# A change to a kernel

A Trainium2 kernel in raw Bass. Each change is traced through the code before it is run; then its result is given, and at the end why.

## The inputs

From the reference program:

~~~python
D_MODEL = 1024
BATCH = 1
SEQ = 256
DEPTH = 2
F32 = jnp.float32
EPS = 1e-6
MEM_LEN = 256
MAX_POS_OFFSET = 1024
SSM_WIDTH = 512
SSM_GROUP = 16
SSM_GROUPS = SSM_WIDTH // SSM_GROUP
SSM_STATE = 64
DT_MIN = 1e-3
DT_MAX = 1e-1
ATT_HEAD_DIM = 64
ATT_SLOTS = 4
DIL_PAIRS = ((128, 1), (512, 4), (2048, 16))
N_DIL = len(DIL_PAIRS)
ATT_HEADS = ATT_SLOTS * N_DIL
ATT_WIDTH = ATT_HEADS * ATT_HEAD_DIM
ATT_OUT = ATT_SLOTS * ATT_HEAD_DIM
BLOCK = 128
ROPE_THETA = 10000.0
X_HEADS = 4
X_HEAD_DIM = 128
X_WIDTH = X_HEADS * X_HEAD_DIM
N_BRANCH = 3
IN_COLS = SSM_WIDTH + 3 * ATT_WIDTH + X_WIDTH + N_BRANCH * D_MODEL
D_FF = 2816
N_EXPERTS = 8
TOP_K = 2
D_FF_EXPERT = 3584
N_DENSE = (DEPTH + 1) // 2
N_MOE = DEPTH // 2
kernel_name = 'hybrid_s5_dilated_memory_moe_block'
~~~

The reference program's inputs, by name, type and shape:

~~~text
x: float32 [1, 256, 1024]
mem: float32 [1, 256, 1024]
positions: int32 [1, 256]
norm_mix: float32 [2, 1024]
w_in: float32 [2, 1024, 6400]
ssm_a_re: float32 [2, 32, 64]
ssm_a_im: float32 [2, 32, 64]
ssm_log_dt: float32 [2, 32]
ssm_b_re: float32 [2, 32, 64, 16]
ssm_b_im: float32 [2, 32, 64, 16]
ssm_c_re: float32 [2, 32, 16, 64]
ssm_c_im: float32 [2, 32, 16, 64]
ssm_d: float32 [2, 512]
ssm_w_glu: float32 [2, 512, 1024]
w_ssm_out: float32 [2, 512, 1024]
att_q_norm: float32 [2, 64]
att_k_norm: float32 [2, 64]
w_att_out: float32 [2, 256, 1024]
norm_mem: float32 [2, 1024]
w_mem_kv: float32 [2, 1024, 1024]
mem_q_norm: float32 [2, 128]
mem_k_norm: float32 [2, 128]
w_mem_out: float32 [2, 512, 1024]
w_o: float32 [2, 1024, 1024]
norm_ffn: float32 [2, 1024]
ffn_w_gate: float32 [1, 1024, 2816]
ffn_w_up: float32 [1, 1024, 2816]
ffn_w_down: float32 [1, 2816, 1024]
moe_w_router: float32 [1, 1024, 8]
moe_w_gate: float32 [1, 8, 1024, 3584]
moe_w_up: float32 [1, 8, 1024, 3584]
moe_w_down: float32 [1, 8, 3584, 1024]
~~~

## The kernel

This version passes the check below. Parts that the changes do not touch are left out, as marked.

~~~python
import math
from contextlib import ExitStack
import numpy as np
import concourse.bass as bass
from concourse import mybir
F32 = mybir.dt.float32
F32R = mybir.dt.float32r
I32 = mybir.dt.int32
ALU = mybir.AluOpType
ACT = mybir.ActivationFunctionType
AX = mybir.AxisListType
P = 128
# ... lines 13 to 21 left out
def decoder_trunk(nc, x_in, mem_in, positions, norm_mix, w_in, a_re, a_im, log_dt, b_re, b_im,
# ... lines 23 to 28 left out
    C = SEQ // P
# ... lines 30 to 33 left out
    SSM = GROUPS * GCH
    KS = SSM // P
# ... lines 36 to 38 left out
    HD = g_q.shape[1]
    SLOTS = w_att_out.shape[1] // HD
    DIL = (1, 4, 16)
    SPAN = 128
    NG = len(DIL)
    HEADS = NG * SLOTS
    AW = HEADS * HD
    XD = g_mq.shape[1]
    XW = w_mem_kv.shape[2] // 2
    XH = XW // XD
    Q0, K0, V0, MQ0, GATE0 = SSM, SSM + AW, SSM + 2 * AW, SSM + 3 * AW, SSM + 3 * AW + XW
# ... lines 50 to 52 left out
    assert SEQ == MEM == 2 * P and 2 * STATE == P and L == 2 and HD == 64 and XD == P
# ... lines 54 to 68 left out
    def sem(name):
        if name not in sems:
            sems[name] = ctx.enter_context(nc.semaphore(name))
        return sems[name]
    def buffers(stack):
        return lambda name, shape, dt=F32: stack.enter_context(nc.sbuf_tensor(name, shape, dt))
    with ctx:
        sb = buffers(ctx)
        ps = ctx.enter_context(nc.psum_tensor("ps", [P, 8, BANK], F32))
# ... lines 78 to 98 left out
        before = sb("before", [P, P])
        ramp_i = sb("ramp_i", [P, SEQ], I32)
        ramp = sb("ramp", [P, SEQ])
        NPAR = 3 * L * KD + L * KS + 2 * L
# ... lines 103 to 105 left out
        dsk = par[:, 3 * L * KD:3 * L * KD + L * KS].rearrange("p (l q) -> p l q", l=L)
# ... lines 107 to 115 left out
        gqk = sb("gqk", [P, L, 2, HD])
        rope = sb("rope", [P, 2, C, HD // 2])
# ... lines 118 to 122 left out
        soT_hi = renamed("soT_hi", [P, KS, SEQ], F32R)
        mem_lo = renamed("mem_lo", [P, KD, MEM], F32R)
        uT = mb("uT", [P, KS, SEQ])
        soT_lo = renamed("soT_lo", [P, KS, SEQ], F32R)
        gT = mb("gT", [P, KS, SEQ])
# ... lines 128 to 130 left out
        gT_hi = renamed("gT_hi", [P, KS, SEQ], F32R)
        bT = mb("bT", [P, NJ // 4, 2, P])
        gT_lo = renamed("gT_lo", [P, KS, SEQ], F32R)
# ... lines 134 to 136 left out
        rgain = mb("rgain", [P, 2, 2, C, HD])
        spT = mb("spT", [P, 12, NJ])
        dt16 = mb("dt16", [NJ, 2])
        rqk = mb("rqk", [P, C, 2 * HEADS])
        rqk2 = mb("rqk2", [P, C, 2 * HEADS])
# ... lines 142 to 150 left out
        invf = eb("invf", [P, HD // 2])
        ang = eb("ang", [P, C, HD // 2])
        turns = eb("turns", [P, C, HD // 2])
        eb("hole", [P, BANK - (2 * C + 1) * HD // 2])
# ... lines 155 to 173 left out
        qkT = lb("qkT", [P, 2, HEADS // 2, SEQ])
        turned = renamed("turned", [P, 2, C, AW], F32)
# ... lines 176 to 240 left out
        oatt = z[:, :, Q0:Q0 + SLOTS * HD]
# ... lines 242 to 294 left out
        SSM_COLS = 6
# ... lines 296 to 298 left out
        ATT_UNITS = C * SLOTS
# ... lines 300 to 302 left out
        assert Q0 + AW <= 3 * BANK and Q0 + 2 * AW <= 4 * BANK and MQ0 + XW <= 7 * BANK
        FILL = [(t, i) for t in range(SSM_COLS + 1, IN_FULL - 1) for i in range(2)][1:]
# ... lines 305 to 314 left out
        assert (SSM_COLS + 1) * BANK >= GATE0 and len(FILL) == UNITS + 2
        BATCHES = (("h", KD // 2), ("ssm", 1), ("b", 2), ("b2", 2), ("c", 2), ("u", KS // 2), ("qk", HEADS // 2), ("mem_qk", XH),
# ... lines 317 to 346 left out
        def _(sp):
# ... lines 348 to 363 left out
            for g, n in ((ssm_d, L * KS), (g_mq, L), (g_mk, L)):
# ... lines 365 to 443 left out
        def _(pool):
            built = sem("pool_chain")
            n = [0]
            def chain(ins):
                n[0] += 1
                ins.then_inc(built, 1)
                pool.wait_ge(built, n[0])
# ... lines 451 to 510 left out
            for i in range(HD // 2):
                nc.gpsimd.memset(invf[:, i:i + 1], float(np.float32(10000.0) ** np.float32(-i / (HD // 2))))
# ... lines 513 to 528 left out
            for l in range(L):
                for qk, g in enumerate((g_q, g_k)):
                    pool.dma_start(gqk[:, l, qk, :], g[l:l + 1, :].to_broadcast([P, HD])).then_inc(params, 16)
# ... lines 532 to 536 left out
            for l in range(L):
# ... lines 538 to 543 left out
                for v in range(NV):
# ... lines 545 to 551 left out
                    if v == 3:
                        rsqrt_mean(flat(rqk2), flat(rqk), HD, (sem("qk_squared"), l + 1), sem("qk_rs"))
# ... lines 554 to 568 left out
        def _(pe):
# ... lines 570 to 634 left out
            def mixer(l):
# ... lines 636 to 670 left out
                part(n, 1, 2, inputs_split, KT)
                if l == 0:
                    for r in range(2):
                        batch([c_raws[0][:, r, q, :] for q in range(4)])
                def scan_inputs():
                    pe.wait_ge(sem("columns_used"), acc[0])
                    for q in range(0, KS, 2):
                        batch([z[:, c, (q + i) * P:(q + i + 1) * P] for i in range(2) for c in range(C)])
                in_halves = [(t, i) for t in range(1, SSM_COLS + 2) for i in range(2)]
                def in_half(k, between=None):
                    t, i = in_halves[k]
                    part(n_in + 2 * t, i, 2, inputs_split, KT, between=between)
                def step_of(t, shape):
                    return t.rearrange(shape, m=2)
                def direct_matrix():
                    pe.wait_ge(sem("mT_zero"), l + 1)
                    if l > 0:
                        pe.wait_ge(sem("bu_used"), NV * l + 1)
                    for j in range(NJ):
                        o = 32 * (j % 4)
                        for r in range(2):
                            last = nc.tensor.matmul(ps[o:o + 32, 6, j // 4 * 32:j // 4 * 32 + 32], b_bars[l][:, r, j, :],
                                                    cT[:, j, r, :], start=r == 0, stop=r == 1, skip_group_check=True)
                    last.then_inc(sem("direct_done"), 1)
                def rotated_input(v):
                    if v == l:
                        pe.wait_ge(sem("mT_ready"), l + 1)
                    if v > 0:
                        pe.wait_ge(sem("bu_used"), NV * l + v)
                    if v >= 2:
                        pe.wait_ge(sem("y_used"), KS * l + v - 1)
                    for r in range(2):
                        col = SEQ + r * HALF
                        for late in range(2):
                            for s, j in enumerate(visit_groups(v)):
                                o = 32 * s
                                u = step_of(uT[o:o + 32, j // 4, :], "p (k m) -> p m k")
                                if late:
                                    last = nc.tensor.matmul(ps[:, 4 + s, col + 1:col + HALF], bT2[o:o + 32, j // 4, r, :],
                                                            u[:, 1, 0:HALF - 1], start=False, stop=True,
                                                            skip_group_check=True)
                                else:
                                    last = nc.tensor.matmul(ps[:, 4 + s, col:col + HALF], bT[o:o + 32, j // 4, r, :],
                                                            u[:, 0, :], start=True, stop=False, skip_group_check=True)
                    last.then_inc(sem("bu_done"), 1)
                def direct_output(v):
                    if v < NV - 1:
                        pe.wait_ge(sem("bu_used"), NV * l + v + 2)
                    nc.tensor.matmul(step_of(ps[:, 6 + v % 2, 0:SEQ], "p (k m) -> p m k")[:, 1, :], mT[:, v, :],
                                     step_of(uT[:, v, :], "p (k m) -> p m k")[:, 1, :], start=True, stop=False,
                                     skip_group_check=True)
                def state_output(v):
                    direct_output(v)
                    if v == 0:
                        pe.wait_ge(sem("second_output_ready"), l + 1)
                    pe.wait_ge(sem("states_ready"), NV * l + v + 1)
                    for m, by in enumerate((cT, cT2)):
                        for r in range(2):
                            for s, j in enumerate(visit_groups(v)):
                                y = step_of(ps[32 * s:32 * s + 32, 6 + v % 2, 0:SEQ], "p (k m) -> p m k")[:, m, :]
                                last = nc.tensor.matmul(y, by[:, j, r, :], wv[v % 2][:, s, r, :], start=False,
                                                        stop=r == 1, skip_group_check=True)
                    last.then_inc(sem("y_done"), 1)
                in_half(0, scan_inputs)
                pe.wait_ge(sem("transposed_used"), tr[0])
                if l == 0:
                    direct_matrix()
                    in_half(1)
                    rotated_input(0)
                else:
                    rotated_input(0)
                    in_half(1)
                    direct_matrix()
                for k in range(2, 2 * SSM_COLS):
                    in_half(k)
                    if k in INPUT_AFTER[l]:
                        rotated_input(INPUT_AFTER[l].index(k) + 1)
                    if k in OUTPUT_AFTER[l]:
                        state_output(OUTPUT_AFTER[l].index(k))
# ... lines 750 to 760 stand in the diff
                def scores(u):
                    if u >= ATT_UNITS:
                        c, hd = (u - ATT_UNITS) // 2, (u - ATT_UNITS) % 2 * 2
                        for i in range(2):
                            last = nc.tensor.matmul(ps[:, 4, i * MEM:(i + 1) * MEM], qmT[:, hd + i, c * P:(c + 1) * P],
                                                    kmT[:, hd + i, :], start=True, stop=True)
                        return last
                    c, s = u // SLOTS, u % SLOTS
                    nk = (c + 1) * P
                    for g in range(NG):
                        hd = g * SLOTS + s
                        o = HD * (hd % 2)
                        bank, col = 4 + g * nk // BANK, g * nk % BANK
                        last = nc.tensor.matmul(ps[:, bank, col:col + nk], qkT[o:o + HD, 0, hd // 2, c * P:(c + 1) * P],
                                                qkT[o:o + HD, 1, hd // 2, 0:nk], start=True, stop=True)
                    return last
                def blocks_of(u):
                    return 4 if u >= ATT_UNITS else NG * (u // SLOTS + 1)
                def transpose_probs(u):
                    for b in range(blocks_of(u)):
                        nc.tensor.transpose(ps[:, 6 + b // 4, b % 4 * P:(b % 4 + 1) * P],
                                            pr[:, u % 2, b * P:(b + 1) * P], ident[:])
                def weigh_values(u):
                    nb = blocks_of(u)
                    for b in range(nb):
                        if u >= ATT_UNITS:
                            hd, kc = (u - ATT_UNITS) % 2 * 2 + b // 2, b % 2
                            o, v = 2 * P + b // 2 * XD, kv[:, kc, XW + hd * XD:XW + (hd + 1) * XD]
                            first, end = kc == 0, kc == 1
                        else:
                            c, s = u // SLOTS, u % SLOTS
                            g, kc = b // (c + 1), b % (c + 1)
                            o, vo = 2 * P, V0 + (g * SLOTS + s) * HD
                            v = z[:, kc, vo:vo + HD]
                            first, end = b == 0, b == nb - 1
                        last = nc.tensor.matmul(ps[:, 5, o:o + v.shape[1]], pT[:, b * P:(b + 1) * P], v,
                                                start=first, stop=end, skip_group_check=True)
                    return last
                def narrow_rows(c, weights=None):
                    pair, width = 2 * (acc[0] % 2), COLS - IN_FULL * BANK
                    if weights is None:
                        pe.wait_ge(sem("columns_used"), acc[0] - 1)
                        weights = split_weights(n_in + LAST_IN + 2, width, 1)
                    w_hi, w_lo = weights
                    for k in range(KD):
                        if c == 0 and k == KD // 2:
                            split_half(2)
                        t = slice(c * P, (c + 1) * P)
                        last = split_product(ps[:, pair + c, 0:width], inputs_split[0][:, k, t], inputs_split[1][:, k, t],
                                             w_hi[:, k, :], w_lo[:, k, :], k == 0, k == KD - 1)
                    if c == C - 1:
                        acc[0] += 1
                        last.then_inc(sem("columns_done"), 1)
                    return weights
                for s in range(UNITS + 2):
                    if s >= 1:
                        pe.wait_ge(sem("slot_used"), (UNITS + 2) * l + s)
                    if 1 <= s <= UNITS:
                        pe.wait_ge(sem("probs_ready"), UNITS * l + s)
                    if s >= 2:
                        pe.wait_ge(sem("probsT_ready"), UNITS * l + s - 1)
                    if 1 <= s <= UNITS:
                        transpose_probs(s - 1)
                    if s >= 2:
                        last = weigh_values(s - 2)
                    if s < UNITS:
                        last = scores(s)
                    last.then_inc(sem("slot_done"), 1)
                    if s < len(FILL):
                        t, i = FILL[s]
                        if t == "glu":
                            if i == 0:
                                pe.wait_ge(sem("glu_operand_ready"), l + 1)
                            part(n_in + GLU_TILE + i, 0, 1, gTs, KS)
                        elif t == "transposes":
                            pe.wait_ge(sem("glu_done"), l + 1)
                            pe.wait_ge(sem("columns_used"), acc[0] - 1)
                            pair = 2 * (acc[0] % 2)
                            for q in range(KS):
# ... lines 840 to 846 left out
                        elif t == "out":
                            pe.wait_ge(sem("columns_used"), COL_TILES * l + SOUT_COL)
                            part(n_in + OUT_TILE, 0, 1, soT, KS)
# ... lines 850 to 858 left out
                part(n + 1, 0, 1, soT, KS)
# ... lines 860 to 873 left out
                part(n + 3, 0, 1, omT, KS)
                part(n + 4, 0, 1, omT, KS, between=lambda: block_pairs(merged, 0, KT, (sem("merged_ready"), 2 * l + 1)))
# ... lines 876 to 1102 left out
        def _(act):
            emptied = [0]
            cols = [0]
            def from_batch(moves):
                act.wait_ge(sem("transposed"), emptied[0] + 1)
                for dst, src, scale in moves(ps[:, 4 + emptied[0] % 4, :]):
                    last = nc.scalar.activation(dst, src, ACT.Copy, scale=scale)
# ... lines 1110 to 1118 left out
            def weights_high(l, count=1):
                for _ in range(count):
# ... lines 1121 to 1127 left out
                    for o in TILE_HALVES:
                        nc.scalar.activation(hi_m[:, m % 2, o], ring[:, n % R, o], ACT.Copy).then_inc(
                            sem("mixer_hi_ready"), 1)
            def take_columns(dst):
                act.wait_ge(sem("columns_done"), cols[0] + 1)
                pair = 2 * (cols[0] % 2)
                for c in range(C):
                    last = nc.scalar.activation(dst[:, c, :], ps[:, pair + c, 0:dst.shape[2]], ACT.Copy,
                                                scale=rs[:, 2 + c:3 + c])
# ... lines 1137 to 1143 left out
            def state_steps(l):
# ... lines 1145 to 1147 left out
                nc.scalar.activation(s[:, 5, :], s[:, 9, :], ACT.Sin, scale=-1.0, bias=half_pi[0:NJ, :])
# ... lines 1149 to 1158 left out
            def tables(l):
                for piece, (j0, j1) in enumerate(TABLE_PIECES):
                    act.wait_ge(sem("phase_ready"), 2 * l + piece + 1)
                    nc.scalar.activation(table(sintab, j0, j1), table(sintab, j0, j1), ACT.Sin, scale=TWO_PI)
                    nc.scalar.activation(table(costab, j0, j1), table(costab, j0, j1), ACT.Sin, scale=-TWO_PI,
                                         bias=half_pi[:]).then_inc(sem("rotation_ready"), 1)
            def mixer(l):
                if l > 0:
                    act.wait_ge(sem("x_ready"), l)
                if l == 0:
                    act.wait_ge(sem("par_transposed"), 1)
                    nc.scalar.activation(par[:], ps[:, 0, 0:NPAR], ACT.Copy).then_inc(sem("par_ready"), 1)
                    act.wait_ge(sem("par_ready"), 1)
                    for q in range(0, KD, 2):
# ... lines 1173 to 1176 left out
                        for i in range(2):
                            last = nc.scalar.activation(xT_hi[:, q + i, :], b[:, i * SEQ:(i + 1) * SEQ], ACT.Copy,
                                                        scale=gains[:, 1, 0, q + i:q + i + 1])
# ... lines 1180 to 1182 left out
                    for q in range(0, KD, 2):
                        act.wait_ge(sem("memT_low"), q // 2 + 1)
                        nc.scalar.activation(memT[:, q:q + 2, :], ps[:, 4 + q // 2 % 4, :].rearrange(
                            "p (k t) -> p k t", k=2), ACT.Copy).then_inc(sem("transposed_used"), 1)
# ... lines 1187 to 1190 left out
                    sum_squares(2, x, "x_squared", z)
                    weights_high(l)
                def input_transposed():
                    for q in range(0, KD, 2):
                        act.wait_ge(sem("transposed"), emptied[0] + 1)
                        b = ps[:, 4 + emptied[0] % 4, :]
                        for i in range(2):
                            last = nc.scalar.activation(in_hi[:, q + i, :], b[:, i * SEQ:(i + 1) * SEQ], ACT.Copy,
                                                        scale=gains[:, 0, l, q + i:q + i + 1])
                        last.then_inc(sem("input_hi_ready"), 1)
                        emptied[0] += 1
                def take_memory(half):
                    act.wait_ge(sem("mem_rs"), 1)
                    act.wait_ge(sem("columns_done"), cols[0] + 1)
                    for c in range(C):
                        last = nc.scalar.activation(kv[:, c, half * BANK:(half + 1) * BANK],
                                                    ps[:, 2 * (cols[0] % 2) + c, :], ACT.Copy, scale=rs[:, c:c + 1])
                    cols[0] += 1
                    last.then_inc(sem("columns_used"), 1)
                if l > 0:
                    input_transposed()
                    weights_high(l)
                    take_memory(0)
                    weights_high(l)
                else:
                    state_steps(l)
                    act.wait_ge(sem("mem_loaded"), 16)
                    sum_squares(0, h, "mem_squared", z)
                    weights_high(l)
                    act.wait_ge(sem("mem_squared"), 1)
                    input_transposed()
                    take_memory(0)
                    act.wait_ge(sem("transposed_used"), batches_to(l, "h"))
                    from_batch(coefficients_moves)
                    weights_high(l)
                    act.wait_ge(sem("x_loaded"), 16)
                    sum_squares(2, x, "x_squared", z)
                weights_high(l)
                take_memory(1)
                if l > 0:
                    tables(l)
                weights_high(l)
                if l == 0:
                    for dst in (bT, bT2):
                        for r in range(2):
                            from_batch(lambda b: input_matrix_moves(dst, r, b))
                act.wait_ge(sem("x_rs"), 2 * l + 1)
                take_columns(z[:, :, 0:BANK])
                if l == 0:
                    act.wait_ge(sem("zeros_ready"), 1)
                    for r in range(2):
                        from_batch(lambda b: output_matrix_moves(r, b))
                for q in range(0, KS, 2):
                    from_batch(pairs(uT, q))
                weights_high(l)
                if l == 0:
                    weights_high(l)
                def take_direct():
                    act.wait_ge(sem("direct_done"), l + 1)
                    for g in range(4):
                        rows = slice(32 * g, 32 * g + 32)
                        last = nc.scalar.activation(mT[rows, :, rows], ps[rows, 6, 0:P].rearrange("p (q c) -> p q c", q=4),
                                                    ACT.Copy)
                    last.then_inc(sem("mT_ready"), 1)
                if l == 0:
                    take_direct()
                if l == 0:
                    act.wait_ge(sem("rope_angle_ready"), 1)
                    nc.scalar.activation(rope[:, 1], ang[:], ACT.Sin)
                    nc.scalar.activation(rope[:, 0], turns[:], ACT.Sin, scale=-1.0,
                                         bias=half_pi[:]).then_inc(sem("rope_ready"), 1)
                    weights_high(l)
                    tables(l)
                def head_squares(src, o, dim, heads, sums, scrap, rows=range(C)):
                    for c in rows:
                        for hd in range(heads):
                            last = nc.scalar.activation(scrap(c, hd), src[:, c, o + hd * dim:o + (hd + 1) * dim],
                                                        ACT.Square, accum_out=sums(c, hd))
                    return last
# ... lines 1270 to 1276 stand in the diff
                        n = k // 2
                        take_columns(z[:, :, n * BANK:(n + 1) * BANK])
                    if k == 2 and l > 0:
                        take_direct()
                    if k in (2, 4, 6):
                        act.wait_ge(sem("columns_used"), cols[0])
                    if k == 3:
                        head_squares(kv, 0, XD, XH, lambda c, hd: rm[:, 1, c, hd:hd + 1],
                                     lambda c, hd: xT_hi[:, XH + hd, c * XD:(c + 1) * XD]).then_inc(sem("mk_squared"), 1)
                    if k in (4, 5):
                        qk_squares(0, k - 4)
                    if k in (6, 7):
                        last = qk_squares(1, k - 6)
                        if k == 7:
                            last.then_inc(sem("qk_squared"), 1)
                    if k == 9:
                        act.wait_ge(sem("mk_rs"), l + 1)
                        for c in range(C):
                            for hd in range(XH):
                                kk = kv[:, c, hd * XD:(hd + 1) * XD]
                                last = nc.scalar.activation(kk, kk, ACT.Copy, scale=rm2[:, 1, c, hd:hd + 1])
                        last.then_inc(sem("mk_ready"), 1)
                act.wait_ge(sem("y_used"), KS * (l + 1))
                nc.scalar.activation(flat(gT), flat(gT), ACT.Gelu_apprx_tanh).then_inc(sem("gelu_ready"), 1)
                act.wait_ge(sem("gelu_ready"), l + 1)
                nc.scalar.activation(flat(gT_hi), flat(gT), ACT.Copy).then_inc(sem("gT_hi_ready"), 1)
                take_columns(z[:, :, SSM_COLS * BANK:(SSM_COLS + 1) * BANK])
                for i in range(0, HEADS // 2, 2):
                    from_batch(pairs(qkT[:, 0], i))
                for i in range(0, XH, 2):
                    from_batch(pairs(kmT, i, lambda k: gmq[:, l, 1:2]))
                weights_high(l)
                for i in range(0, HEADS // 2, 2):
                    from_batch(pairs(qkT[:, 1], i))
                for i in range(0, XH, 2):
                    from_batch(pairs(qmT, i, lambda k: gmq[:, l, 0:1]))
                head_squares(z, MQ0, XD, XH, lambda c, hd: rm[:, 0, c, hd:hd + 1],
                             lambda c, hd: cT[:, (c * XH + hd) * 2:(c * XH + hd + 1) * 2].rearrange(
                                 "p j r c -> p (j r c)")).then_inc(sem("mq_squared"), 1)
                weights_high(l)
                for s in range(UNITS + 2):
                    if 1 <= s <= UNITS:
                        w = (4 if s > ATT_UNITS else NG * ((s - 1) // SLOTS + 1)) * P
                        act.wait_ge(sem("slot_done"), (UNITS + 2) * l + s + 1)
                        nc.scalar.activation(pT[:, 0:w], flat_banks(6, 2)[:, 0:w], ACT.Copy).then_inc(
                            sem("probsT_ready"), 1)
                    if s < ATT_UNITS:
                        w = NG * (s // SLOTS + 1) * P
                        act.wait_ge(sem("max_ready"), UNITS * l + s + 1)
                        nc.scalar.activation(pr[:, s % 2, 0:w], sc[:, s % 2, 0:w], ACT.Exp, scale=-1.0,
                                             bias=stat[:, s, 0:1], accum_out=stat[:, s, 1:2]).then_inc(
                                                 sem("probs_ready"), 1)
                    elif s < UNITS:
                        c, hd = (s - ATT_UNITS) // 2, (s - ATT_UNITS) % 2 * 2
                        act.wait_ge(sem("max_ready"), UNITS * l + s + 1)
                        for i in range(2):
                            last = nc.scalar.activation(
                                pr[:, s % 2, i * MEM:(i + 1) * MEM], ps[:, 4, i * MEM:(i + 1) * MEM], ACT.Exp,
                                scale=scale_mq[:, c, hd + i:hd + i + 1], bias=rm[:, 0, c, hd + i:hd + i + 1],
                                accum_out=rm[:, 1, c, hd + i:hd + i + 1])
                        last.then_inc(sem("probs_ready"), 1)
                    if s < AHEAD - 1:
                        weights_high(l)
                    if s < len(FILL):
                        t, i = FILL[s]
                        if t == "glu":
                            if i == 0:
                                act.wait_ge(sem("columns_done"), cols[0] + 1)
                                act.wait_ge(sem("columns_used"), cols[0])
                                pair = 2 * (cols[0] % 2)
                                nc.scalar.activation(sig, ps[:, pair:pair + 2, :], ACT.Sigmoid).then_inc(
                                    sem("columns_used"), 1)
                            cols[0] += 1
                        elif t == "transposes":
                            act.wait_ge(sem("columns_done"), cols[0] + 1)
                            pair = 2 * (cols[0] % 2)
                            nc.scalar.activation(flat(soT_hi), flat_banks(pair, 2), ACT.Copy).then_inc(
                                sem("soT_hi_ready"), 1)
                            cols[0] += 1
# ... lines 1356 to 1368 left out
                def operand_high(dst, q):
                    act.wait_ge(sem("transposed"), emptied[0] + 1)
                    b = ps[:, 4 + emptied[0] % 4, :]
                    nc.scalar.activation(dst[:, q:q + 2, :], b.rearrange("p (k t) -> p k t", k=2),
                                         ACT.Copy).then_inc(sem("xT_hi_ready"), 1)
# ... lines 1374 to 1391 left out
            def hi_part(src, src_full, m, shift, after=True, up=None):
# ... lines 1393 to 1397 left out
                nc.scalar.activation(hi[:, m % H, :], src, ACT.Copy).then_inc(sem("hi_ready"), 1)
            def dense():
# ... lines 1400 to 1403 left out
                for half in range(2):
                    act.wait_ge(sem("columns_done"), COL_TILES - 1 + half)
                    split(half, 0, False, 1)
                    for q in range(half * KT, (half + 1) * KT, 2):
                        act.wait_ge(sem("transposed"), emptied[0] + 1)
                        b = ps[:, 4 + emptied[0] % 4, :]
                        for i in range(2):
                            last = nc.scalar.activation(hT_hi[:, q + i, :], b[:, i * SEQ:(i + 1) * SEQ], ACT.Copy,
                                                        scale=gains[:, 2, 0, q + i:q + i + 1])
# ... lines 1413 to 1417 left out
                def silu(gate_done, bank=0):
                    act.wait_ge(sem("split_used"), gate_done)
                    for c in range(C):
                        o = slice(c * 256, (c + 1) * 256)
                        last = nc.scalar.activation(gate_act[:, o], ps[:, bank + c, 0:256], ACT.Silu,
                                                    scale=rs[:, 2 + c:3 + c])
                    last.then_inc(sem("silu_done"), 1)
                def act_hi(f, dst=aT_hi, bank=2):
                    act.wait_ge(sem("actT_done"), f)
                    nc.scalar.activation(dst[:, 0:BANK], ps[:, bank, :], ACT.Copy).then_inc(sem("aT_hi_ready"), 1)
# ... lines 1428 to 1443 left out
                for k in range(KD):
                    last = nc.scalar.activation(xT_hi[:, k, :], memT[:, k, :], ACT.Copy, scale=gains[:, 1, 1, k:k + 1])
                last.then_inc(sem("memory_hi_ready"), 1)
                next_batches = [0]
                def from_next_batch(moves):
                    next_batches[0] += 1
                    act.wait_ge(sem("next_batch_done"), next_batches[0])
                    for dst, src, scale in moves(ps[:, 3, :]):
                        last = nc.scalar.activation(dst, src, ACT.Copy, scale=scale)
# ... lines 1453 to 1476 left out
            def experts():
# ... lines 1478 to 1490 left out
                for c in range(C):
                    last = nc.scalar.activation(h_hi[:, c, :], x[:, c, :], ACT.Copy, scale=rs[:, 2 + c:3 + c])
                last.then_inc(sem("h_hi_ready"), 1)
                act.wait_ge(sem("logits_ready"), 1)
                for c in range(C):
                    last = nc.scalar.activation(lg[:, c, :], lg[:, c, :], ACT.Exp, scale=rs[:, 2 + c:3 + c])
                last.then_inc(sem("routes_exp"), 1)
                split(2, 0)
                def gathered_high(pair, odd, half):
                    k = slice(half * KT, (half + 1) * KT)
                    act.wait_ge(sem("xe_scaled"), 2 * pair + 1 + half)
                    nc.scalar.activation(xe_hi[:, k], xe[:, k, odd * P:(odd + 1) * P], ACT.Copy).then_inc(
                        sem("xe_hi_ready"), 1)
                def expert(pair, odd, last_one):
# ... lines 1505 to 1512 left out
                    def act_hi(a, down_done, dst=aT_hi):
                        act.wait_ge(sem("actT_done"), a)
                        act.wait_ge(sem("split_used"), down_done)
                        nc.scalar.activation(dst[:, 0:BANK], ps[:, 2, :], ACT.Copy).then_inc(sem("aT_hi_ready"), 1)
# ... lines 1517 to 1538 left out
                    if last_one:
                        rest = slice(BANK, D)
                        act.wait_ge(sem("y_half_done"), e // NE + 1)
                        nc.scalar.activation(y_hi[:, 0:BANK], ps[:, 4, :], ACT.Copy).then_inc(sem("y_half_hi_ready"), 1)
                    act.wait_ge(sem("split_used"), M + s0 + MOE_TILES)
                    nc.scalar.activation(y_hi[:, rest], flat_banks(4, 2)[:, rest], ACT.Copy).then_inc(
# ... lines 1545 to 1569 left out
        def _(dve):
# ... lines 1571 to 1573 left out
            def chain(ins):
                n[0] += 1
                ins.then_inc(done, 1)
                dve.wait_ge(done, n[0])
# ... lines 1578 to 1737 left out
                state_rates(l)
                weights_low(l)
                state_coefficients(l)
                weights_low(l)
                input_low(l)
                weights_low(l)
                state_matrices(l)
                weights_low(l)
                table_turns()
                weights_low(l)
                rotary_angles()
                table_coarse(l)
                weights_low(l)
                table_fine()
                weights_low(l)
                table_folds()
            def ssm(l):
                weights_low(l)
                for v in range(NV):
                    if v < 2:
                        dve.wait_ge(sem("rotation_ready"), 2 * l + v + 1)
                    cos, sin = costab[:, 4 * v:4 * v + 4, :], sintab[:, 4 * v:4 * v + 4, :]
                    bu = ps[:, 4:8, SEQ:2 * SEQ].rearrange("p s (r t) -> p s r t", r=2)
                    dve.wait_ge(sem("bu_done"), NV * l + v + 1)
                    V.tensor_tensor(wa[:], bu, spread(cos, 2, 2), ALU.mult)
                    last = V.tensor_tensor(wb[:], bu, spread(sin, 2, 2), ALU.mult)
                    last.then_inc(sem("bu_used"), 1)
                    weights_low(l)
                    dve.wait_ge(sem("bu_used"), NV * l + v + 1)
                    w = wv[v % 2]
                    if v >= 2:
                        dve.wait_ge(sem("y_done"), NV * l + v - 1)
                    V.tensor_tensor(w[:, :, 0, :], wa[:, :, 0, :], wb[:, :, 1, :], ALU.add)
                    chain(V.tensor_tensor(w[:, :, 1, :], wa[:, :, 1, :], wb[:, :, 0, :], ALU.subtract))
                    if v > 0:
                        dve.wait_ge(sem("states_ready"), NV * l + v)
                    if l == 0 and v > 0:
                        skip_path(l, v - 1)
                    for s, j in enumerate(visit_groups(v)):
                        for r in range(2):
                            last = V.tensor_tensor_scan(wp[:, s, r, :], spT[:, 1, j:j + 1].to_broadcast([P, HALF]),
                                                        w[:, s, r, :], 0.0, ALU.mult, ALU.add)
                    n[0] += 1
                    last.then_inc(done, 1)
                    weights_low(l)
                    if l > 0 and v > 0:
                        skip_path(l, v - 1)
                    dve.wait_ge(done, n[0])
                    V.tensor_tensor(wc[:], wp[:], spread(cos, 2, 2), ALU.mult)
                    V.tensor_tensor(wp[:], wp[:], spread(sin, 2, 2), ALU.mult).then_inc(sem("states_turned"), 1)
                if l > 0:
                    weights_low(l)
            def skip_path(l, q):
                dve.wait_ge(sem("y_done"), NV * l + q + 1)
                if q == 0:
                    dve.wait_ge(params, 16 * 2 * L)
                V.scalar_tensor_tensor(out=gT[:, q, :], in0=uT[:, q, :], scalar=dsk[:, l, q:q + 1],
                                       in1=ps[:, 6 + q % 2, 0:SEQ], op0=ALU.mult,
                                       op1=ALU.add).then_inc(sem("y_used"), 1)
            def attention_inputs(l):
                dve.wait_ge(sem("rgain_ready"), l + 1)
                dve.wait_ge(sem("states_turned"), NV * (l + 1))
                a, b = turned[:, 0], turned[:, 1]
                a_, b_ = (t.rearrange("p c (h d) -> p c h d", d=HD) for t in (a, b))
                lo_, hi_ = slice(0, HD // 2), slice(HD // 2, HD)
                def rotate(i):
                    dve.wait_ge(sem("columns_used"), COL_TILES * l + 2 + (3, 4)[i])
                    own = z[:, :, Q0 + i * AW:Q0 + (i + 1) * AW]
                    for r, t in enumerate((a, b)):
                        for c in range(C):
                            last = V.tensor_tensor(t[:, c, :].rearrange("p (h d) -> p h d", d=HD),
                                                   own[:, c, :].rearrange("p (h d) -> p h d", d=HD),
                                                   spread(rgain[:, i, r, c, :], 1, HEADS), ALU.mult)
                    chain(last)
                    dve.wait_ge(sem("qk_squared"), l + 1)
                    by_head = own.rearrange("p c (h d) -> p c h d", d=HD)
                    V.tensor_tensor(by_head[:, :, :, lo_], a_[:, :, :, lo_], b_[:, :, :, hi_], ALU.subtract)
                    return V.tensor_tensor(by_head[:, :, :, hi_], b_[:, :, :, lo_], a_[:, :, :, hi_], ALU.add)
                def norm(i):
# ... lines 1817 to 1828 stand in the diff
                weights_low(l)
            def attention(l):
                def take(u):
                    if u >= ATT_UNITS:
                        c, hd = (u - ATT_UNITS) // 2, (u - ATT_UNITS) % 2 * 2
                        chain(V.reciprocal(rm2[:, 1, c, hd:hd + 2], rm[:, 1, c, hd:hd + 2]))
                        return V.tensor_tensor(omem[:, c, hd * XD:(hd + 2) * XD].rearrange("p (h d) -> p h d", d=XD),
                                               ps[:, 5, 2 * P:BANK].rearrange("p (h d) -> p h d", d=XD),
                                               spread(rm2[:, 1, c, hd:hd + 2], 2, XD), ALU.mult)
                    c, s = u // SLOTS, u % SLOTS
                    chain(V.reciprocal(stat[:, u, 2:3], stat[:, u, 1:2]))
                    return V.tensor_scalar(oatt[:, c, s * HD:(s + 1) * HD], ps[:, 5, 2 * P:2 * P + HD],
                                           stat[:, u, 2:3], None, ALU.mult)
                if l == 0:
                    dve.wait_ge(sem("mask_ready"), 1)
                for s in range(UNITS + 2):
                    if s == GLU_AT // 2:
                        dve.wait_ge(sem("mq_rs"), l + 1)
                    dve.wait_ge(sem("slot_done"), (UNITS + 2) * l + s + 1)
                    if s >= 2:
                        last = take(s - 2)
                    if s < ATT_UNITS:
                        c = s // SLOTS
                        w = NG * (c + 1) * P
                        if s >= 2:
                            dve.wait_ge(sem("probs_ready"), UNITS * l + s - 1)
                        last = V.scalar_tensor_tensor(
                            out=sc[:, s % 2, 0:w], in0=ps[:, 4:6, :].rearrange("p b n -> p (b n)")[:, 0:w],
                            scalar=-HD ** -0.5, in1=mask[:, c * NG * P:c * NG * P + w], op0=ALU.mult, op1=ALU.subtract)
                        last.then_inc(sem("slot_used"), 1)
                        dve.wait_ge(sem("slot_used"), (UNITS + 2) * l + s + 1)
                        V.tensor_reduce(stat[:, s, 0:1], sc[:, s % 2, 0:w], AX.X, ALU.min).then_inc(sem("max_ready"), 1)
                    elif s < UNITS:
                        c, hd = (s - ATT_UNITS) // 2, (s - ATT_UNITS) % 2 * 2
                        last = V.tensor_reduce(rm2[:, 0, c, hd:hd + 2], ps[:, 4, :].rearrange("p (h m) -> p h m", m=MEM),
                                               AX.X, ALU.max)
                        last.then_inc(sem("slot_used"), 1)
                        dve.wait_ge(sem("slot_used"), (UNITS + 2) * l + s + 1)
                        V.scalar_tensor_tensor(out=rm[:, 0, c, hd:hd + 2], in0=rm2[:, 0, c, hd:hd + 2], scalar=-1.0,
                                               in1=scale_mq[:, c, hd:hd + 2], op0=ALU.mult,
                                               op1=ALU.mult).then_inc(sem("max_ready"), 1)
                    else:
                        last.then_inc(sem("slot_used"), 1)
                    if s < AHEAD:
                        weights_low(l)
                    if s == GLU_AT // 2:
                        dve.wait_ge(sem("gT_hi_ready"), l + 1)
                        V.tensor_tensor(flat(gT_lo), flat(gT), flat(gT_hi).bitcast(F32), ALU.subtract).then_inc(
                            sem("glu_operand_ready"), 1)
                    if s == GLU_AT + 2:
                        dve.wait_ge(sem("columns_used"), COL_TILES * l + VALUE_COL - 1)
                        dve.wait_ge(sem("columns_done"), COL_TILES * l + VALUE_COL)
                        pair = 2 * ((VALUE_COL - 1) % 2)
                        V.tensor_tensor(sout, ps[:, pair:pair + 2, :], sig, ALU.mult).then_inc(sem("columns_used"), 1)
                        dve.wait_ge(sem("columns_used"), COL_TILES * l + VALUE_COL)
                        V.memset(stat[:, 0, 3:4], 0.0).then_inc(sem("glu_done"), 1)
                    if s >= 1 and FILL[s - 1][0] == "transposes":
                        dve.wait_ge(sem("soT_hi_ready"), l + 1)
                        pair = 2 * ((SOUT_COL - 1) % 2)
                        V.tensor_tensor(flat(soT_lo), ps[:, pair:pair + 2, :].rearrange("p b n -> p (b n)"),
                                        flat(soT_hi).bitcast(F32), ALU.subtract).then_inc(sem("columns_used"), 1)
            cols = [0]
            def gate_of(b, half):
                return z[:, :, GATE0 + b * D + half * BANK:GATE0 + b * D + (half + 1) * BANK]
            def gated(b, half):
                dve.wait_ge(sem("columns_done"), cols[0] + 1)
                pair = 2 * (cols[0] % 2)
                g = gate_of(b, half)
                dst = merged[:, :, half * BANK:(half + 1) * BANK] if b == 0 else g
                V.tensor_tensor(dst, ps[:, pair:pair + 2, :], g, ALU.mult).then_inc(sem("columns_used"), 1)
                cols[0] += 1
            def add_branch(b, half):
                o = slice(half * BANK, (half + 1) * BANK)
                dve.wait_ge(sem("columns_used"), cols[0])
                last = V.tensor_tensor(merged[:, :, o], merged[:, :, o], gate_of(b, half), ALU.add)
                if b == 2:
                    last.then_inc(sem("merged_ready"), 1)
                else:
                    chain(last)
# ... lines 1908 to 2211 left out
~~~

## The check

Each version is built for the chip and then run in the instruction-level simulator with its race detector on. The run must end, and the outputs must be finite and agree with the reference within bounds. A version can fail by a data race, a semaphore race, a deadlock, NaN or inf, wrong values, a read of memory that it has not written, or a refusal by the build. The simulator fills memory that was never written with NaN and refuses most reads of bytes that still belong to an earlier tile.

## Change 1, to the kernel above

~~~diff
--- before.py
+++ after.py
@@ -750,11 +750,12 @@
                 def head_blocks(src, o, count, wait):
                     for i in range(0, count, 2):
                         batch([src[:, c, o + (i + d) * P:o + (i + d + 1) * P] for d in range(2) for c in range(C)], wait)
-                head_blocks(z, Q0, HEADS // 2, (sem("qk_ready"), 2 * l + 1))
+                pe.wait_ge(sem("y_used"), KS * (l + 1))
+                head_blocks(z, Q0, HEADS // 2, (sem("queries_ready"), l + 1))
                 head_blocks(kv, 0, XH, (sem("mk_ready"), l + 1))
                 all_columns = acc[0]
                 def keys_and_memory_queries():
-                    head_blocks(z, Q0 + AW, HEADS // 2, (sem("qk_ready"), 2 * l + 2))
+                    head_blocks(z, Q0 + AW, HEADS // 2, (sem("keys_ready"), l + 1))
                     head_blocks(z, MQ0, XH, (sem("columns_used"), all_columns))
                 in_half(2 * SSM_COLS, keys_and_memory_queries)
                 pe.wait_ge(sem("transposed_used"), tr[0])
@@ -1270,7 +1271,17 @@
                 def qk_squares(i, c):
                     return head_squares(z, Q0 + i * AW, HD, HEADS, lambda c, hd: rqk[:, c, i * HEADS + hd:i * HEADS + hd + 1],
                                         lambda c, hd: xT_hi[:, 3 * c + hd // 4, hd % 4 * HD:(hd % 4 + 1) * HD], (c,))
+                def norm_queries():
+                    act.wait_ge(sem("queries_turned"), l + 1)
+                    act.wait_ge(sem("qk_rs"), l + 1)
+                    for c in range(C):
+                        for hd in range(HEADS):
+                            own = z[:, c, Q0 + hd * HD:Q0 + (hd + 1) * HD]
+                            last = nc.scalar.activation(own, own, ACT.Copy, scale=rqk2[:, c, hd:hd + 1])
+                    last.then_inc(sem("queries_ready"), 1)
                 for k in range(1, 2 * SSM_COLS):
+                    if k == 2 * SSM_COLS - 1:
+                        norm_queries()
                     if l > 0 or k > 2:
                         weights_high(l)
                     if k % 2 == 0:
@@ -1817,12 +1828,12 @@
                     by_head = z[:, :, Q0 + i * AW:Q0 + (i + 1) * AW].rearrange("p c (h d) -> p c h d", d=HD)
                     dve.wait_ge(sem("qk_rs"), l + 1)
                     V.tensor_tensor(by_head, by_head, spread(rqk2[:, :, i * HEADS:(i + 1) * HEADS], 3, HD),
-                                    ALU.mult).then_inc(sem("qk_ready"), 1)
-                chain(rotate(0))
+                                    ALU.mult).then_inc(sem("keys_ready"), 1)
+                rotate(0).then_inc(sem("queries_turned"), 1)
                 if l > 0:
                     weights_low(l)
                 skip_path(l, NV - 1)
-                norm(0)
+                dve.wait_ge(sem("queries_turned"), l + 1)
                 chain(rotate(1))
                 weights_low(l)
                 norm(1)
~~~

### Trace

1. The hunks in order.
 - PE: a new `pe.wait_ge(sem("y_used"), KS * (l + 1))`; the query transposes now wait `queries_ready` at l+1. They read z and write banks 4 to 7.
 - PE: the key transposes wait `keys_ready` at l+1 in place of `qk_ready` at 2l+2.
 - ACT: new `norm_queries`, 24 in-place Copies on z columns Q0 to Q0+AW scaled by rqk2, called at k = 2·6−1 = 11 before that trip's `weights_high`.
 - DVE: norm(1) increments `keys_ready`; rotate(0) increments `queries_turned` and is no longer chained; norm(0) becomes a wait on `queries_turned`.

2. Is the new ACT instruction legal and complete? `nc.scalar.activation(own, own, ACT.Copy, scale=rqk2[:, c, hd:hd + 1])` has fp32 SBUF operands and a [P, 1] scale, the form used for kk with rm2. rqk2 is [P, 2, 24]; heads 0 to 11 of row c are the query factors that `rqk2[:, :, i * HEADS:(i + 1) * HEADS]` gave norm(0) with i = 0. Columns are 512+64·hd, first 512:576, middle (hd = 6) 896:960, last 1216:1280. The full width 768 is covered for both c, and the product is unchanged.

3. Who writes those bytes first? z queries come from column tiles n = 1 and 2 (512 to 1535). rotate(0) waits `columns_used` at 2+3 = 5, which is two memory columns plus n = 0, 1, 2, and also `qk_squared`, so ACT's squares have read z. Its last operation increments `queries_turned`, on which ACT waits. rqk2 comes from Pool's `rsqrt_mean` with `qk_rs`, on which ACT also waits at l+1. In layer 1 Pool rewrites rqk2 only after `qk_squared` reaches 2, given by ACT at k = 7 of that layer, behind ACT's reads of layer 0. The Trainium skill's page on PSUM says ScalarE and VectorE queues are strict FIFO, and the increment sits on the last producing instruction of each run. This closes.

4. Does DVE stay ordered with itself? rotate(1) overwrites `turned`, which rotate(0)'s last two operations read. skip_path(3) touches uT, gT and bank 7 between them, and `dve.wait_ge(sem("queries_turned"), l + 1)` stands before `chain(rotate(1))`. The vector page warns that program order alone does not make dependent operations safe; here a wait exists. The `n`/`done` pair both lose one step, so later chain values still match. norm(1) writes keys 1280:2048, disjoint from ACT's 512:1280.

5. Can the transposes hit banks 6 and 7 before DVE has read y? Formerly `qk_ready` came after skip_path(3) in DVE order. `queries_ready` can now come before it, since rotate(0) precedes it. The added wait asks y_used for 4 and then 8; skip_path(0..3) give four per layer. PE issued state_output(3) earlier, so `y_done` is already on its way. The wait closes the bank question and adds no cycle.

6. Can ACT's stop at k = 11 starve PE? High weight tiles are counted from T, the number needed through column tile 0. in_half(k) needs T+1+k. In both layers `take_columns(z[:, :, 0:BANK])` needs T highs issued before it. Layer 0 then issues three visible calls (two after uT, one after rope) and eight at k = 3 to 10: at least T+11. Layer 1 issues one after uT and ten at k = 1 to 10: at least T+11. So in_half(10) has its high part before norm_queries.

7. Does `queries_turned` need in_half(11)? rotate(0) needs `states_turned` 4. That needs rotated_input(3), and skip_path(2) in DVE trip v = 3, thus state_output(2). INPUT_AFTER and OUTPUT_AFTER are left out. But PE's loop must issue four outputs at k ≤ 11, one per k through `index(k)`, and bank reuse through y_used forces their order, so state_output(2) is at k ≤ 10. Its direct_output waits `bu_used` 4, so rotated_input(3) precedes it. No need of in_half(11) appears there.

8. Does DVE take the low part of tile T+12 before rotate(0)? That low part presumably waits for the high part, and would close a cycle if ACT issued that high part only after norm_queries. The body of weights_low is left out. Counting after ssm in layer 0: one call before norm(1), one after it, AHEAD in attention. ACT after k = 10: one at k = 11, two more, AHEAD−1 in attention. Both give AHEAD+2, so if both streams reach the same tile there, DVE stands before rotate(0) at ACT's count after k = 10. Layer 1 has one extra call after rotate(0), so one tile less. A second fact agrees: FILL[0] is in_half(13), needing T+14, which DVE has before attention. No cycle.

9. Could ACT write qkT while rotate(1) still uses `turned`? `renamed("turned", ...)` follows qkT with an equal 12 KiB, so the bytes may be shared; the definition of `renamed` is left out. ACT first writes qkT after take_columns of n = 6, which needs in_half(11) and so tile T+12's low part. DVE takes that low part before `chain(rotate(1))`. That gives no order behind rotate(1), with or without the removed norm(0), so a doubt remains here if the bytes are shared.

10. Remaining waits. Pool's `qk_rs` needs `qk_squared`, given at k = 7, and its v = 3 work; neither needs ACT's k = 11. ACT's later `y_used` wait needs skip_path(3), behind rotate(0), which needs nothing from norm_queries. In layer 1 the `weights_low` after rotate(0) comes after the increment, so even a wait on ACT's k = 11 there resolves. `qk_ready` has lost all printed increments and all printed waits; whether an omitted line waits on it cannot be seen. The new semaphores each have one incrementing engine, once per layer.

11. What of attention's write of oatt onto z queries? DVE's `take` follows `slot_done`, PE follows its transposes, and those follow `queries_ready`. ACT's writes are therefore finished, and the key transposes follow `keys_ready` after norm(1).

12. Weighing: no certain fault appears. The riskiest new access is ACT's in-place scaling of z between rotate(0) and the PE transposes, closed by the `queries_turned` and `queries_ready` waits; the riskiest stall is ACT before its k = 11 weights, closed by the counts of steps 6 to 8. An unseen `qk_ready` wait, or a weight count hidden in omitted lines, remains as doubt. The forecast is a pass.

Verdict before the run: it passes the check (chance of passing: 87 in 100).

### Result

The version passed the check. It also gave the right result on a Trainium2 chip.

## Why change 1 passed

A near version failed with a data race:

~~~text
PsumBankConflict: PSUM bank conflict (core 0): PE WRITE(ps) and the earlier DVE READ(ps) both use PSUM bank 7, partitions 0-31, and nothing orders them: the earlier instruction is DVE instruction #230 and engine PE is only synchronized with DVE instructions through #229.
[cut]
~~~

From that version to this one:

~~~diff
--- before.py
+++ after.py
@@ -751,4 +751,5 @@
                     for i in range(0, count, 2):
                         batch([src[:, c, o + (i + d) * P:o + (i + d + 1) * P] for d in range(2) for c in range(C)], wait)
+                pe.wait_ge(sem("y_used"), KS * (l + 1))
                 head_blocks(z, Q0, HEADS // 2, (sem("queries_ready"), l + 1))
                 head_blocks(kv, 0, XH, (sem("mk_ready"), l + 1))
~~~

The easiest break was PSUM bank 7. For the last group, `skip_path(l, NV - 1)` reads `ps[:, 6 + q % 2, 0:SEQ]` with q = 3, which is bank 7. Query transposes write into banks 4 to 7.

Before the change, PE waited on `qk_ready`, incremented by `norm(0)`, which DVE issued after that read. Now `rotate(0)` increments `queries_turned` before the read; ACT scales the queries and increments `queries_ready`. That chain therefore says nothing about the read.

`pe.wait_ge(sem("y_used"), KS * (l + 1))` supplies the missing order. The four `skip_path` calls of a layer each increment `y_used`, so the values 4 and 8 are reached only after the bank 7 read.

The near version differs by that line alone. Its message has PE synchronized "only ... through #229" while DVE #230 reads bank 7. Likely #229 is the last instruction of `rotate(0)` and #230 is `skip_path(0, 3)`: with l = 0 the `weights_low` between them is skipped.

The rule comes from the message and the PSUM skill page: different engines must be ordered by bank and quadrant, not by address. That page lists a TensorE write against a VectorE read as a hardware error. The near version on the chip: not run.

The trace in hindsight. Step 5 decided it: it saw `queries_ready` come before `skip_path(3)` and closed it with the added `y_used` wait.

Step 7 gives a false reason: "bank reuse through y_used forces their order". In the printed state-space code of PE only `rotated_input` waits on `y_used`, for at most two of a layer's outputs, so that wait does not put output 2 ahead of output 3. `state_output(3)` waits on `states_ready`, whose increment is left out and presumably follows `states_turned`. `states_turned` for v = 3 follows `skip_path(2)`, which needs three `y_done`. That order keeps output 2 ahead of output 3, so the conclusion stands.

Step 7 rested on the left-out INPUT_AFTER and OUTPUT_AFTER; steps 8 and 9 on the unseen bodies of `weights_low` and `renamed`. Recounted, T+14 and AHEAD+2 hold; T+11 holds only as a lower bound for ACT before norm_queries, the count being T+12.

The pass settles the doubts over an unseen `qk_ready` wait and a stall at k = 11 for this build.

To carry over. When work moves to another engine and its ready signal is raised earlier, list which other accesses the old signal also ordered, PSUM bank reads included, and find a wait that now covers each.
